# A change to a kernel

A Trainium2 kernel in raw Bass for eight cores. Each change is traced through the code before it is run; then its result is given, and at the end why.

## The inputs

From the reference program:

~~~python
D_MODEL = 4096
BATCH = 4
SEQ = 2048
DEPTH = 1
DEC_BATCH = 128
DEC_SEQ = 4
PAST_LEN = 16384
PAGE_SIZE = 128
N_MEM = 256
D_POOL = 3 * D_MODEL // 8
D_CONV = 3 * D_MODEL // 8
D_XATTN = D_MODEL - D_POOL - D_CONV
N_XHEADS = 4
XHEAD_DIM = D_XATTN // N_XHEADS
POOL_WINDOWS = (2, 4, 8, 16)
N_POOL_GROUPS = len(POOL_WINDOWS)
POOL_GROUP = D_POOL // N_POOL_GROUPS
POOL_STATE = max(POOL_WINDOWS) - 1
CONV_WIDTH = 31
CONV_STATE = CONV_WIDTH - 1
D_IN = 2 * D_POOL + 3 * D_CONV + 2 * D_XATTN
EPS = 1e-6
kernel_name = "pool_conv_memory_hybrid_step"
def setup_inputs(seed: int = 0) -> dict:
    key = jax.random.key(seed)
    ks = jax.random.split(key, 24)
    f32 = jnp.float32
    nrm = lambda k, shape, scale: jax.random.normal(k, shape, f32) * scale
    return {
        "x_prompt": nrm(ks[0], (BATCH, SEQ, D_MODEL), 1.0),
        "mem_prompt": nrm(ks[1], (BATCH, N_MEM, D_MODEL), 1.0),
        "x_sample": nrm(ks[2], (DEC_BATCH, DEC_SEQ, D_MODEL), 1.0),
        "cache_mem_k": nrm(ks[3], (DEPTH, DEC_BATCH, N_MEM, N_XHEADS, XHEAD_DIM), 1.0),
        "cache_mem_v": nrm(ks[4], (DEPTH, DEC_BATCH, N_MEM, N_XHEADS, XHEAD_DIM), 1.0),
        "state_pool": nrm(ks[5], (DEPTH, DEC_BATCH, POOL_STATE, D_POOL), 1.0),
        "state_conv": nrm(ks[6], (DEPTH, DEC_BATCH, CONV_STATE, D_CONV), 0.5),
        "norm_g": 1.0 + nrm(ks[7], (DEPTH, D_MODEL), 0.02),
        "mem_norm_g": 1.0 + nrm(ks[8], (DEPTH, D_MODEL), 0.02),
        "w_in": nrm(ks[9], (DEPTH, D_MODEL, D_IN), D_MODEL ** -0.5),
        "w_mem_k": nrm(ks[10], (DEPTH, D_MODEL, D_XATTN), D_MODEL ** -0.5),
        "w_mem_v": nrm(ks[11], (DEPTH, D_MODEL, D_XATTN), D_MODEL ** -0.5),
        "w_pool": nrm(ks[12], (DEPTH, N_POOL_GROUPS, POOL_GROUP, POOL_GROUP), POOL_GROUP ** -0.5),
        "pool_scale": 1.0 + nrm(ks[13], (DEPTH, D_POOL), 0.02),
        "w_dw": nrm(ks[14], (DEPTH, CONV_WIDTH, D_CONV), CONV_WIDTH ** -0.5),
        "b_dw": nrm(ks[15], (DEPTH, D_CONV), 0.01),
        "conv_ln_g": 1.0 + nrm(ks[16], (DEPTH, D_CONV), 0.02),
        "conv_ln_b": nrm(ks[17], (DEPTH, D_CONV), 0.01),
        "w_pw": nrm(ks[18], (DEPTH, D_CONV, D_CONV), D_CONV ** -0.5),
        "w_out": nrm(ks[19], (DEPTH, D_MODEL, D_MODEL), D_MODEL ** -0.5),
        "final_norm_g": 1.0 + nrm(ks[20], (D_MODEL,), 0.02),
    }
~~~

## The kernel

This version passes the check below. Parts that the changes do not touch are left out, as marked.

~~~python
import contextlib
import collections
import numpy as np
import concourse.bass as bass
import concourse.mybir as mybir
from concourse.bass_utils import run_bass_kernel_spmd
F32 = mybir.dt.float32
BF16 = mybir.dt.bfloat16
AF = mybir.ActivationFunctionType
ALU = mybir.AluOpType
AX = mybir.AxisListType
ENGS = ("pe", "act", "dve", "pool", "sp")
NCORES = 8
D = 4096
NPR = 1024
NH = 32
NS = 64
NT = NPR + NH + NS
# ... lines 19 to 21 left out
C_G, C_MG, C_PSC, C_BDW, C_LNG, C_LNB, C_WDW, C_INV, C_END = 0, 32, 64, 76, 88, 100, 112, 484, 548
U_U, U_GA, U_V, U_GG, U_GB, U_Q, U_GC = 0, 12, 24, 36, 48, 60, 68
NSLOT = 6
# ... lines 25 to 39 left out
class Sched:
# ... lines 41 to 60 left out
    def _sem(self, key):
        if key not in self.sems:
            self.sems[key] = self.stack.enter_context(self.nc.semaphore("s%d" % self.nsem))
# ... lines 64 to 71 left out
    def deps(self, eng, r, w):
        need = {}
        def add(ev):
            key, val, src = ev
            if src == eng and eng == "pe":
                return
            if val > need.get(key, 0):
                need[key] = val
        for b in r:
            for ev in b.w:
                add(ev)
            if b.psum:
                for ev in b.r:
                    if ev[2] != eng:
                        add(ev)
        for b in w:
            for o in [b] + b.alias:
                for ev in o.w:
                    add(ev)
                for ev in o.r:
                    add(ev)
        for key, val in need.items():
            self._wait(eng, key, val)
# ... lines 95 to 102 left out
    def op(self, eng, fn, r=(), w=(), wa=(), t=0.0):
        self.deps(eng, r, tuple(w) + tuple(wa))
        key = ("eng", eng)
        sem = self._sem(key)
        self.cnt[key] += 1
        fn(self.h[eng]).then_inc(sem, 1)
        self._mark((key, self.cnt[key], eng), r, w, wa)
        self.t[eng] += t
    def dma(self, eng, fn, r=(), w=(), wa=(), sembuf=None):
        self.deps(eng, r, tuple(w) + tuple(wa))
        sb = sembuf or (w[0] if w else r[0])
        if sb.dsem is None:
            self.nbuf += 1
            sb.dsem = ("dma", sb.name, self.nbuf)
        sem = self._sem(sb.dsem)
        self.cnt[sb.dsem] += 16
        fn(self.h[eng]).then_inc(sem, 16)
        self._mark((sb.dsem, self.cnt[sb.dsem], "dma"), r, w, wa)
# ... lines 121 to 125 left out
def build_program(loads_rec=None):
# ... lines 127 to 131 left out
    x_d = din("x", [NT, D])
    mem_d = din("mem", [256, D])
# ... lines 134 to 137 left out
    cs_d = din("consts", [128, C_END])
    id_d = din("ident", [128, 128])
# ... lines 140 to 154 left out
    with contextlib.ExitStack() as st:
        S = Sched(nc, st)
        ntile = [0]
        def raw(name, off, shape, dt):
            ntile[0] += 1
            n = 1
            for s_ in shape:
                n *= s_
            size = n * (4 if dt is F32 else 2)
            assert off % 32 == 0 and BASE + off + size <= TOP, (name, off, size, TOP - BASE)
            return nc.alloc_sbuf_tensor_at("%s_%d" % (name, ntile[0]), [128] + list(shape), dt, offset=BASE + off), size
        def at(name, off, shape, dt):
            t, size = raw(name, off, shape, dt)
            return t, S.buf(name, [(off, off + size)])
        HTS = 32 * NT * 2
        HT, _ = raw("HT", 0, [32, NT], BF16)
        HTb = [S.buf("HT%d" % i, [(kc * NT * 2 + i * 256, kc * NT * 2 + min(NT, i * 128 + 128) * 2) for kc in range(32)])
# ... lines 172 to 174 left out
        slots = [at("slot", o + 4096 * i, [2048], BF16) for i in range(NSLOT)]
        o += 4096 * NSLOT
        CS, CSb = at("CS", o, [C_END], F32)
        o += 2208
        IDB, IDb = at("IDB", o, [128], BF16)
        o += 256
        ONES, ONb = at("ONES", o, [128], BF16)
        o += 256
        NST, _ = raw("NST", o, [36], F32)
        NSTb = [S.buf("NST%d" % i) for i in range(11)]
        o += 160
        R = o
        R_SS = R + 26112
        R_YB = R + 34816
        R_AT = R + 73984
        R_Q = R + 87040
        R_EA = R + 99200
        R_HI = R + 107904
        R_LO = R + 110080
        R_END = R + 112000
        CCA = [at("CCA", R + 2176 * j, [W], BF16) for j in range(12)]
        SS, SSb = at("SS", R_SS, [W], F32)
        QS, _ = raw("QS", R_SS + 4352, [W], F32)
# ... lines 198 to 201 left out
        def y_tile(j, p):
            oo = R_YB + 4352 * p
            return (raw("YB", oo, [W], F32)[0],
                    [S.buf("YB%d_0" % j, [(oo, oo + 2048)]), S.buf("YB%d_1" % j, [(oo + 2048, oo + 4096)]),
                     S.buf("YB%d_2" % j, [(oo + 4096, oo + 4352)])])
        for j in range(12):
            t, tb = y_tile(j, j % 9)
            YB.append(t)
            YBb.append(tb)
        YF3 = [y_tile(j, 9 + j) for j in range(3)]
        EU, _ = raw("EU", R_AT, [EUW], F32)
        EUp = S.buf("EUp", [(R_AT, R_AT + 4224)])
        EUs = S.buf("EUs", [(R_AT + 4224, R_AT + 5440)])
        TW = [at("TW", R_AT + 5440 * (1 + i), [EUW], F32) for i in range(2)]
        SGt, SGtb = at("SGt", R_AT + 5440 * 2, [W], F32)
        PL = [at("PL", R_AT + 16320 + 2176 * i, [W], BF16) for i in range(3)]
        WP, WPb = at("WP", R_AT + 22848, [3, 384], BF16)
        T16, T16b = at("T16", R_AT + 25152, [16], F32)
        EA, EAb = [], []
        for i in range(2):
            EA.append(raw("EA", R_EA + 4224 * i, [NH + NPR], F32)[0])
            EAb.append([S.buf("EA%d" % i, [(R_EA + 4224 * i, R_EA + 4224 * i + 4224)])])
        ESA, ESAb = at("ESA", R_EA + 8448, [16, 34], F32)
        SQ, SQb = at("SQ", R_EA + 10624, [544], F32)
        SGS = [at("SGS", R_END + 1024 + 256 * i, [NS], F32) for i in range(2)]
        HM, _ = raw("HM", R_YB + 5 * 4352, [32, 256], BF16)
# ... lines 228 to 239 stand in the diff
        QC, _ = raw("QC", q_off[7], [1, W], BF16)
        Qt = [QA[:, c, :] for c in range(5)] + [QB[:, 0, :], QB[:, 1, :], QC[:, 0, :]]
        Qb = [[S.buf("Q%d_%d" % (c, i), [(q_off[c] + 256 * i, q_off[c] + min(2176, 256 * i + 256))]) for i in range(9)] for c in range(8)]
        MU, MUb = at("MU", R_EA, [W], F32)
        RS, RSb = at("RS", R_EA + 4352, [W], F32)
        HI, HIb = at("HI", R_HI, [W], BF16)
        LO, LOb = at("LO", R_LO, [W], BF16)
        LNX = [at("LNX", R_SS + 2176 * POS[j], [W], BF16) for j in range(12)]
        CCB = [at("CCB", R + 52224 + 2176 * j, [W], BF16) for j in range(12)]
        c_off = [R + 80512] + q_off[0:7]
        CCC = [at("CCC", c_off[c], [W], BF16) for c in range(8)]
        SGB, SGBb = at("SGB", R + 82688, [W], F32)
        KT, KTb = at("KT", R_EA, [8, 256], BF16)
        PB, PBb = at("PB", R_EA + 4096, [4, 256], BF16)
        OS, OSb = at("OS", R_EA + 6144, [8, NS], F32)
        SM = [at("SM", R_EA + 8192 + 64 * i, [16], F32) for i in range(4)]
        PTS, PTSb = at("PTS", R + 97920, [8, NS], BF16)
# ... lines 257 to 262 left out
        YT = [at("YT", R + 82688 + 2048 * i, [512], F32) for i in range(2)]
        YT += [at("YT", 65536 + 2048 * i, [512], F32) for i in range(2)]
        JK, JKb = at("JK", 65536 + 4096, [512], BF16)
        SSQ, _ = raw("SSQ", 65536 + 5120, [9, 8], F32)
# ... lines 267 to 270 left out
        FG, FGb = at("FG", slot_o, [D], F32)
        PZ = [st.enter_context(nc.psum_tensor("pz%d" % i, [128, 1024], F32)) for i in range(3)]
        PS = [st.enter_context(nc.psum_tensor("ps%d" % i, [128, 512], F32)) for i in range(2)]
        PZ16 = [t.bitcast(BF16) for t in PZ]
        PS16 = [t.bitcast(BF16) for t in PS]
        PZb = [S.buf("pz%d" % i, [(i * 4096, i * 4096 + 4096)], True) for i in range(3)]
        PSb = [S.buf("ps%d" % i, [(12288 + i * 2048, 14336 + i * 2048)], True) for i in range(2)]
        PO = [(PZ[i // 2][:, (i % 2) * 512:(i % 2) * 512 + 512], S.buf("po%d" % i, [(i * 2048, i * 2048 + 2048)], True))
              for i in range(6)]
        PO += [(PS[i][:, :], S.buf("po%d" % (6 + i), [(12288 + i * 2048, 14336 + i * 2048)], True)) for i in range(2)]
        rot = {"pz": 0, "ps": 0}
        def pz():
            i = rot["pz"] % 3
            rot["pz"] += 1
            return i
        def ps():
            i = rot["ps"] % 2
            rot["ps"] += 1
            return i
# ... lines 290 to 302 stand in the diff
                s = free_slots.popleft()
                load_slot[k] = s
                n = 1536 if name == "pw" else 2048
                S.dma("pool", lambda e: e.dma_start(out=slots[s][0][:, 0:n], in_=LD[name][i]), w=[slots[s][1]])
        def w_get(name, i):
            k = wst["get"]
            wst["get"] += 1
            if recording:
                rec.append((name, i))
                return k % NSLOT
            assert loads[k] == (name, i) and k in load_slot, (k, loads[k], name, i)
            return load_slot[k]
# ... lines 315 to 321 stand in the diff
        def mm(out, lhsT, rhs, start, stop, r, w):
            n = 1
            for s_ in rhs.shape[1:]:
                n *= s_
            S.op("pe", lambda e: e.matmul(out, lhsT=lhsT, rhs=rhs, start=start, stop=stop), r=r, w=w, t=max(64, n) / 2400 + 0.0025)
        def sync_est(eng):
            S.t[eng] = max(S.t[eng], S.t["pe"])
        def act(out, in_, func, r, w, n, wa=(), **kw):
            S.op("act", lambda e: e.activation(out=out, in_=in_, func=func, **kw), r=r, w=w, wa=wa, t=n / 1200 + 0.25)
        def acopy(out, in_, r, w, n, wa=()):
            S.op("act", lambda e: e.copy(out=out, in_=in_), r=r, w=w, wa=wa, t=n / 1200 + 0.2)
        def tt(out, a, b, op, r, w, n, wa=()):
            S.op("dve", lambda e: e.tensor_tensor(out=out, in0=a, in1=b, op=op), r=r, w=w, wa=wa, t=n / 960 + 0.13)
        def ts(out, a, s1, s2, op0, op1, r, w, n, wa=()):
            if s2 is None:
                S.op("dve", lambda e: e.tensor_scalar(out=out, in0=a, scalar1=s1, scalar2=None, op0=op0), r=r, w=w, wa=wa, t=n / 960 + 0.13)
            else:
                S.op("dve", lambda e: e.tensor_scalar(out=out, in0=a, scalar1=s1, scalar2=s2, op0=op0, op1=op1), r=r, w=w, wa=wa,
                     t=n / 960 + 0.13)
        def stt(out, a, s, b, op0, op1, r, w, n, wa=()):
            S.op("dve", lambda e: e.scalar_tensor_tensor(out=out, in0=a, scalar=s, in1=b, op0=op0, op1=op1), r=r, w=w, wa=wa,
                 t=n / 960 + 0.13)
        bg = collections.deque()
        done = set()
        def bg_run(until):
            while bg and S.t["dve"] < until:
                try:
                    next(bg[0][1])
                except StopIteration:
                    done.add(bg[0][0])
                    bg.popleft()
        def bg_need(name):
            while bg and name not in done:
                try:
                    next(bg[0][1])
# ... lines 357 to 372 stand in the diff
                 r=[nb], w=[nb])
            S.op("dve", lambda e: e.reciprocal(out=NST[0:rows, 24 + i:25 + i], in_=NST[0:rows, 12 + i:13 + i]), r=[nb], w=[nb])
            S.op("act", lambda e: e.activation(out=xn[0:rows, 0:2048], in_=xt[0:rows, 0:2048], func=AF.Copy, scale=NST[0:rows, 24 + i:25 + i]),
# ... lines 376 to 385 stand in the diff
                    k = pz()
                    t16, tb = PZ16[k], PZb[k]
# ... lines 388 to 395 stand in the diff
                    r=[tb, CSb], wa=[dstb], t=1.2)
        SEGB = [HTb[0:4], HTb[4:8], HTb[8:9]]
        def seg_ops(sl, half, seg, lo, zi, si, rhsb):
            view = slots[sl][0][:, :].rearrange("p (k n) -> p k n", k=16)
            for k in range(16):
                kc = half * 16 + k
                for sg in seg:
                    if sg < 2:
                        out, a, b, tb = PZ[zi][:, sg * 512:(sg + 1) * 512], sg * 512, sg * 512 + 512, PZb[zi]
                    else:
                        out, a, b, tb = PS[si][:, 0:NT - lo], lo, NT, PSb[si]
                    mm(out, view[:, k, :], HT[:, kc, a:b], kc == 0, kc == 31, [slots[sl][1]] + SEGB[sg], [tb])
        def unit(idx, lo):
            zi, si = pz(), ps()
            for half in range(2):
                sl = w_get("in", 2 * idx + half)
                seg_ops(sl, half, (0, 1, 2), lo, zi, si, None)
                w_release(sl)
            bg_run(S.t["pe"] - 2.0)
            sync_est("dve")
# ... lines 416 to 434 stand in the diff
            wc = C_WDW + j * 31
            tmp = SQ[:, 0:496].rearrange("p (s k) -> p s k", s=16)
            ys = YB[j][:, NPR:W].rearrange("p (s r) -> p s r", s=16)
            for t_ in range(4):
                tt(tmp, ESA[:, :, t_:t_ + 31], CS[:, wc:wc + 31][:, None, :].broadcast_to([128, 16, 31]), ALU.mult, [ESAb, CSb], [SQb], 496)
                S.op("dve", lambda e, t_=t_: e.tensor_reduce(out=ys[:, :, t_:t_ + 1], in_=tmp, axis=AX.X, op=ALU.add),
                     r=[SQb], w=[YBb[j][2]], t=0.65)
            ts(ys, ys, col(C_BDW + j), None, ALU.add, None, [YBb[j][2], CSb], [YBb[j][2]], NS)
# ... lines 443 to 448 stand in the diff
        def sq_add(j, h):
            a, b = h * 544, h * 544 + 544
            if j == 0:
                S.op("dve", lambda e: e.tensor_copy(out=QS[:, a:b], in_=SQ[:]), r=[SQb], w=[QSb[h]], t=0.6)
            else:
                tt(QS[:, a:b], QS[:, a:b], SQ[:], ALU.add, [SQb, QSb[h]], [QSb[h]], 544)
        def conv_gen(j):
            b = j % 2
            wc = C_WDW + j * 31
            for k in range(31):
                for h in range(2):
                    o_ = YB[j][:, h * 512:(h + 1) * 512]
                    i_ = EA[b][:, 2 + k + h * 512:2 + k + h * 512 + 512]
                    if k == 0:
                        ts(o_, i_, col(wc), col(C_BDW + j), ALU.mult, ALU.add, [EAb[b][0], CSb], [YBb[j][h]], 400)
                    else:
                        stt(o_, i_, col(wc + k), o_, ALU.mult, ALU.add, [EAb[b][0], CSb, YBb[j][h]], [YBb[j][h]], 512)
# ... lines 466 to 475 left out
            if j < 3:
                S.dma("sp", lambda e: e.dma_start(out=y_d[128 * j:128 * j + 128, 0:W], in_=YB[j][:]), r=YBb[j], w=[spb[j]])
            yield
        spb = [S.buf("sp%d" % j) for j in range(3)]
        def eus_load(j):
            S.dma("sp", lambda e: e.dma_start(out=EU[:, NH + NPR:], in_=spin_d[j]), w=[EUs])
        def u_evac(j, zi, si):
            g = j // 3
            wdt = POOLW[g]
            es = EU[:, NH + NPR:].rearrange("p (s r) -> p s r", s=16)
            acopy(EU[:, 0:NH], PS[si][:, 0:NH], [PSb[si]], [EUp], NH)
            acopy(es[:, :, 15:19], PS[si][:, NH:NH + NS].rearrange("p (s r) -> p s r", s=16), [PSb[si]], [], NS, wa=[EUs])
            acopy(EU[:, NH:NH + NPR], PZ[zi][:, :], [PZb[zi]], [], NPR, wa=[EUp])
            S.dma("sp", lambda e: e.dma_start(out=pss_d[j], in_=EU[:, NH + NPR:]), r=[EUs])
            S.dma("sp", lambda e: e.dma_start(out=psp_d[j], in_=EU[:, NH + NPR - 15:NH + NPR]), r=[EUp])
            sync_est("dve")
            S.t["dve"] += 1.0
            src, srcb = EU, [EUp, EUs]
            for l in range(1, g + 2):
                off = 1 << (l - 1)
                lo = (1 << l) - 1
                d_, db_ = TW[l % 2]
                tt(d_[:, lo:EUW], src[:, lo:EUW], src[:, lo - off:EUW - off], ALU.add, srcb, [db_], EUW)
                src, srcb = d_, [db_]
            pl, plb = PL[j % 3]
            stt(pl[:, 0:NPR], src[:, NH:NH + NPR], 1.0 / wdt, EU[:, NH:NH + NPR], ALU.mult, ALU.subtract, srcb + [EUp], [plb], NPR)
            ic = C_INV + g * 16
            tt(T16[:], src[:, NH:NH + 16], CS[:, ic:ic + 16], ALU.mult, srcb + [CSb], [T16b], 16)
            tt(pl[:, 0:16], T16[:], EU[:, NH:NH + 16], ALU.subtract, [T16b, EUp], [plb], 16)
            stt(pl[:, NPR:W].rearrange("p (s r) -> p s r", s=16), src[:, NH + NPR:].rearrange("p (s r) -> p s r", s=16)[:, :, 15:19],
                1.0 / wdt, es[:, :, 15:19], ALU.mult, ALU.subtract, srcb + [EUs], [plb], NS)
            if j < 11:
                eus_load(j + 1)
        def wp_load(g):
            S.dma("pool", lambda e: e.dma_start(out=WP[:].rearrange("p a b -> p (a b)"), in_=w_pool_d[g]), w=[WPb])
        def ga_evac(j, zi, si):
            act(SGt[:, NPR:W], PS[si][:, 0:NS], AF.Silu, [PSb[si]], [SGtb], NS)
            act(SGt[:, 0:NPR], PZ[zi][:, :], AF.Silu, [PZb[zi]], [], NPR, wa=[SGtb])
        def mix(j):
            g, dj = j // 3, j % 3
            z, s = pz(), ps()
            for cc in range(3):
                for sg, (a, b) in enumerate(((0, 512), (512, 1024), (1024, W))):
                    out, tb = (PZ[z][:, a:b], PZb[z]) if sg < 2 else (PS[s][:, 0:NS], PSb[s])
                    mm(out, WP[:, cc, dj * 128:(dj + 1) * 128], PL[cc][0][:, a:b], cc == 0, cc == 2, [WPb, PL[cc][1]], [tb])
            sync_est("dve")
            stt(CCA[j][0][:, NPR:W], PS[s][:, 0:NS], col(C_PSC + j), SGt[:, NPR:W], ALU.mult, ALU.mult, [PSb[s], SGtb, CSb], [CCA[j][1]], NS)
            stt(CCA[j][0][:, 0:NPR], PZ[z][:, :], col(C_PSC + j), SGt[:, 0:NPR], ALU.mult, ALU.mult, [PZb[z], SGtb, CSb], [CCA[j][1]], NPR)
# ... lines 524 to 526 left out
        def k_unit(c):
            z = pz()
            for half in range(2):
                sl = w_get("mk", 2 * c + half)
                view = slots[sl][0][:, :].rearrange("p (k n) -> p k n", k=16)
                for k in range(16):
                    kc = half * 16 + k
                    mm(PZ[z][:, 0:256], view[:, k, :], HM[:, kc, :], kc == 0, kc == 31, [slots[sl][1]] + HMb, [PZb[z]])
                w_release(sl)
            kst, kb = KST[nkst[0] % 2]
            nkst[0] += 1
            acopy(kst[:], PZ[z][:, 0:256], [PZb[z]], [kb], 256)
            S.dma("sp", lambda e: e.dma_start(out=mk_d[c], in_=kst[:]), r=[kb], wa=[mkb], sembuf=kb)
        def v_unit(v):
            z = pz()
            for q in range(4):
                sl = w_get("mv", 4 * v + q)
                view = slots[sl][0][:, :].rearrange("p (k n) -> p k n", k=8)
                for k in range(8):
                    kc = q * 8 + k
                    for m in range(2):
                        mm(PZ[z][:, m * 512:m * 512 + 256], HM[:, kc, m * 128:(m + 1) * 128], view[:, k, :], kc == 0, kc == 31,
                           [slots[sl][1], HMb[m]], [PZb[z]])
                w_release(sl)
            for m in range(2):
                kst, kb = KST[nkst[0] % 2]
                nkst[0] += 1
                acopy(kst[:], PZ[z][:, m * 512:m * 512 + 256], [PZb[z]], [kb], 256)
# ... lines 555 to 621 stand in the diff
        def flush_mix():
            while pend:
                mix(pend.pop(0))
        def run_unit(kind, i):
            if TRACE:
                print("%8.1f dve %8.1f bg %d  %s %d" % (S.t["pe"], S.t["dve"], len(bg), kind, i))
            if kind == "u":
                flush_mix()
                u_evac(i, *unit(U_U + i, NPR))
            elif kind == "ga":
                z = unit(U_GA + i, NPR + NH)
                flush_mix()
                ga_evac(i, *z)
                pend.append(i)
            elif kind == "k":
                k_unit(i)
            elif kind == "v":
                v_unit(i)
            elif kind == "gg":
                gg_evac(i, *unit(U_GG + i, NPR))
                flush_mix()
            elif kind == "q":
                q_unit(i)
            elif kind == "vv":
                z = unit(U_V + i, NPR)
                flush_mix()
                v_evac(i, *z)
        def q_unit(c):
            zi, si = unit(U_Q + c, NPR + NH)
            acopy(Qt[c][:, NPR:W], PS[si][:, 0:NS], [PSb[si]], [Qb[c][8]], NS)
            acopy(Qt[c][:, 0:NPR], PZ[zi][:, :], [PZb[zi]], Qb[c][0:8], NPR)
        def pair(j):
            run_unit("gg", j)
            run_unit("vv", j)
        def idle(j):
            return j < 2 or "conv%d" % (j - 2) in done
        def stats():
            zz = []
            for src, sbs in ((SS, [SSb]), (QS, QSb)):
                z, s = pz(), ps()
                zz.append((z, s))
                acopy(HI[:], src[:], sbs, [HIb], W)
                tt(LO[:], src[:], HI[:], ALU.subtract, sbs + [HIb], [LOb], W)
                for part, pb in ((HI, HIb), (LO, LOb)):
                    for sg, (a, b) in enumerate(((0, 512), (512, 1024), (1024, W))):
                        out, tb = (PZ[z][:, a:b], PZb[z]) if sg < 2 else (PS[s][:, 0:NS], PSb[s])
                        mm(out, ONES[:], part[:, a:b], part is HI, part is LO, [ONb, pb], [tb])
            (z, s), (z2, s2) = zz
            ts(MU[:, NPR:W], PS[s][:, 0:NS], 1.0 / 1536, None, ALU.mult, None, [PSb[s]], [MUb], NS)
            ts(MU[:, 0:NPR], PZ[z][:, :], 1.0 / 1536, None, ALU.mult, None, [PZb[z]], [], NPR, wa=[MUb])
            tt(RS[:], MU[:], MU[:], ALU.mult, [MUb], [RSb], W)
            stt(RS[:, NPR:W], PS[s2][:, 0:NS], 1.0 / 1536, RS[:, NPR:W], ALU.mult, ALU.subtract, [PSb[s2], RSb], [RSb], NS)
            stt(RS[:, 0:NPR], PZ[z2][:, :], 1.0 / 1536, RS[:, 0:NPR], ALU.mult, ALU.subtract, [PZb[z2], RSb], [RSb], NPR)
        def ln_gen(js, first):
            if first:
                act(RS[:], RS[:], AF.Sqrt, [RSb], [RSb], W, scale=1.0, bias=EPS)
                S.op("dve", lambda e: e.reciprocal(out=RS[:], in_=RS[:]), r=[RSb], w=[RSb], t=7.0)
                yield
            for j in js:
                y, yb = YF3[j] if j < 3 else (YB[j], YBb[j])
                tt(y[:], y[:], MU[:], ALU.subtract, yb + [MUb], yb, W)
# ... lines 683 to 692 stand in the diff
            if ready is None and "conv11" in done:
                ready = S.t["dve"] + 8
            if ready is not None and S.t["pe"] >= ready:
                ready = 1e9
                stats()
                bg.append(("ln0", ln_gen((9, 10, 11, 3, 4, 5, 6, 7, 8), True)))
                if back:
                    bg.append(("ln1", ln_gen((0, 1, 2), False)))
# ... lines 701 to 703 left out
            elif kl:
                for _ in range(2):
                    if kl:
                        run_unit(*kl.popleft())
                if al:
                    run_unit(*al.popleft())
            elif al:
                run_unit(*al.popleft())
            else:
                if not back:
                    back = True
                    flush_mix()
                    for i in range(3):
                        S.dma("sp", lambda e, i=i: e.dma_start(out=YF3[i][0][:], in_=y_d[128 * i:128 * i + 128, 0:W]), r=[spb[i]], w=YF3[i][1])
                    if ready == 1e9:
                        bg.append(("ln1", ln_gen((0, 1, 2), False)))
# ... lines 720 to 724 left out
                run_unit("q", ql.popleft())
        assert ready == 1e9
        bg_need("ln1")
        S.dma("pool", lambda e: e.dma_start(out=KT[:], in_=mk_d.rearrange("c p m -> p c m")), r=[mkb], w=[KTb])
        def softmax(z, k):
            sm, smb = SM[k % 4]
            tv = PZ[z][:, :].rearrange("p (h n) -> p h n", h=4)
            S.op("dve", lambda e: e.tensor_reduce(out=sm[:, 0:4], in_=tv, axis=AX.X, op=ALU.max), r=[PZb[z]], w=[smb], t=1.2)
            ts(sm[:, 4:8], sm[:, 0:4], -1.0 / 16, None, ALU.mult, None, [smb], [smb], 4)
            for h in range(4):
                act(tv[:, h, :], tv[:, h, :], AF.Exp, [PZb[z], smb], [], 256, wa=[PZb[z], smb], scale=1.0 / 16, bias=sm[:, 4 + h:5 + h],
                    accum_out=sm[:, 8 + h:9 + h])
            S.op("dve", lambda e: e.reciprocal(out=sm[:, 12:16], in_=sm[:, 8:12]), r=[smb], w=[smb], t=0.1)
            tt(PB[:], tv, sm[:, 12:16][:, :, None].broadcast_to([128, 4, 256]), ALU.mult, [PZb[z], smb], [PBb], 1024)
        def p_transpose():
            z = pz()
            tv = PZ16[z][:, 0:1024].rearrange("p (k n) -> p k n", k=8)
            for h in range(4):
                for mc in range(2):
                    S.op("pe", lambda e, h=h, mc=mc: e.transpose(out=tv[:, 2 * h + mc, :], in_=PB[:, h, mc * 128:(mc + 1) * 128],
                                                                 identity=IDB[:]), r=[PBb, IDb], w=[PZb[z]], t=0.06)
            return tv, PZb[z]
        def qk_prompt(ti):
            z = pz()
            for h in range(4):
                for ec in range(2):
                    c = 2 * h + ec
                    mm(PZ[z][:, h * 256:(h + 1) * 256], Qt[c][:, ti * 128:(ti + 1) * 128], KT[:, c, :], ec == 0, ec == 1,
                       [Qb[c][ti], KTb], [PZb[z]])
            softmax(z, ti)
        def tr_prompt(ti):
            tv, tb = p_transpose()
            a, b = ti * 128, ti * 128 + 128
            acopy(QA[:, :, a:b], tv[:, 0:5, :], [tb], [Qb[c][ti] for c in range(5)], 640)
            acopy(QB[:, :, a:b], tv[:, 5:7, :], [tb], [Qb[c][ti] for c in (5, 6)], 256)
            acopy(QC[:, :, a:b], tv[:, 7:8, :], [tb], [Qb[7][ti]], 128)
        def qk_sample(q):
            z = pz()
            for jj in range(4):
                s_ = 4 * q + jj
                w0 = NPR + (4 * s_ if s_ < 8 else 4 * s_ - 28)
                sl = w_get("ck", s_)
                view = slots[sl][0][:, :].rearrange("p (c m) -> p c m", c=8)
# ... lines 768 to 774 left out
        def tr_sample(q):
            tv, tb = p_transpose()
# ... lines 777 to 781 left out
        def pv_sample(q):
            z = pz()
            for jj in range(4):
                s_ = 4 * q + jj
                sl = w_get("cv", s_)
                view = slots[sl][0][:, :].rearrange("p (m e) -> p m e", m=2)
# ... lines 788 to 794 left out
        for j in range(12):
            zi, si = unit(U_GB + j, NPR + NH)
# ... lines 797 to 800 left out
            sl = w_get("pw", j)
            view = slots[sl][0][:, 0:1536].rearrange("p (k n) -> p k n", k=12)
            z, s = pz(), ps()
            for kc in range(12):
                for sg, (a, b) in enumerate(((0, 512), (512, 1024), (1024, W))):
                    out, tb = (PZ[z][:, a:b], PZb[z]) if sg < 2 else (PS[s][:, 0:NS], PSb[s])
# ... lines 807 to 816 left out
        def wo_load():
# ... lines 818 to 820 left out
            t, tb = wo_free.popleft()
# ... lines 822 to 837 left out
        for c in range(8):
            b = c % 2
            zi, si = unit(U_GC + c, NPR + NH)
# ... lines 841 to 852 left out
        OT = [(128 * i, 128 * i, 128) for i in range(8)] + [(NPR, NPR + NH, NS)]
# ... lines 854 to 857 left out
        def xr_load():
# ... lines 859 to 863 left out
            t0, x0, rows = OT[ti]
# ... lines 865 to 868 left out
        def yf_load():
# ... lines 870 to 874 left out
            t0, x0, rows = OT[ti]
            S.dma("sp", lambda e: e.dma_start(out=YF[m % 6][0][0:rows, :], in_=y_d[t0:t0 + rows, p * 1024:(p + 1) * 1024]),
                  r=[ydb[ti]], w=[YF[m % 6][1]])
        for n, (blk, ti) in enumerate(order):
            t0, x0, rows = OT[ti]
# ... lines 880 to 887 left out
            for q in range(4):
                t, tb = wo_list[4 * blk + q]
                for k in range(8):
                    kc = 8 * q + k
# ... lines 892 to 898 left out
            if not last:
                S.dma("sp", lambda e: e.dma_start(out=y_d[t0:t0 + rows, blk * 512:(blk + 1) * 512], in_=yt[0:rows, :]),
                      r=[yb], wa=[ydb[ti]], sembuf=yb)
# ... lines 902 to 906 left out
            else:
# ... lines 908 to 914 left out
                def put(src, sb_, c0, c1):
                    S.dma("sp", lambda e: e.dma_start(out=y_d[t0:t0 + rows, c0:c1], in_=src[0:rows, 0:c1 - c0]), r=[sb_], sembuf=sb_)
# ... lines 917 to 933 left out
def _host_inputs(inp):
# ... lines 935 to 940 left out
    sp = np.zeros((128, 1536, 19), np.float32)
# ... lines 942 to 965 left out
    for c in range(NCORES):
        b, half = c // 2, c % 2
# ... lines 968 to 986 left out
def kernel(**inputs):
# ... lines 988 to 993 left out
    R = res.results
# ... lines 995 to 1002 left out
    for c in range(NCORES):
        b, half = c // 2, c % 2
# ... lines 1005 to 1017 left out
~~~

## The check

Each version is built for the chip and then run in the instruction-level simulator with its race detector on. The run must end, and the outputs must be finite and agree with the reference within bounds. A version can fail by a data race, a semaphore race, a deadlock, NaN or inf, wrong values, a read of memory that it has not written, or a refusal by the build. The simulator fills memory that was never written with NaN and refuses most reads of bytes that still belong to an earlier tile.

## Change 1, to the kernel above

~~~diff
--- before.py
+++ after.py
@@ -228,12 +228,13 @@
         HMb = [S.buf("HM%d" % i, [(R_YB + 5 * 4352 + kc * 512 + i * 256, R_YB + 5 * 4352 + kc * 512 + i * 256 + 256)
                                   for kc in range(32)]) for i in range(2)]
         KST = [at("KST", R_END, [256], F32), at("KST", R_YB + 5 * 4352 + 16384, [256], F32)]
-        XT = [at("XT", R, [D], F32), at("XT", R + 16384, [D], F32)]
+        XT = [at("XT", R, [D], F32), at("XT", R + 16384, [D], F32), at("XT", R_YB + 5 * 4352, [D], F32)]
         XN, XNb = [], []
-        for i, oo in enumerate((R_YB + 4352, R_YB + 3 * 4352)):
+        for i, oo in enumerate((R_YB + 4352, R_YB + 3 * 4352, R_AT + 5440)):
             XN.append(raw("XN", oo, [D], BF16)[0])
             XNb.append([S.buf("XN%d_%d" % (i, h), [(oo + 4096 * h, oo + 4096 * h + 4096)]) for h in range(2)])
         IDF, IDFb = at("IDF", R_AT, [128], F32)
+        slots += [at("slot", R_AT + 13632 + 4096 * i, [2048], BF16) for i in range(2)]
         q_off = [R_Q + 2176 * c for c in range(5)] + [R_HI, R_LO, R + 78336]
         QA, _ = raw("QA", q_off[0], [5, W], BF16)
         QB, _ = raw("QB", q_off[5], [2, W], BF16)
@@ -290,13 +291,13 @@
         recording = loads_rec is None
         rec = []
         loads = loads_rec or []
-        wst = {"issue": 0, "get": 0}
-        free_slots = collections.deque(range(NSLOT))
+        wst = {"issue": 0, "get": 0, "limit": 0}
+        free_slots = collections.deque((0, 1, 2, 3, NSLOT, NSLOT + 1, 4, 5))
         load_slot = {}
         def w_fill():
             if recording:
                 return
-            while free_slots and wst["issue"] < len(loads):
+            while free_slots and wst["issue"] < min(len(loads), wst["limit"]):
                 k = wst["issue"]
                 wst["issue"] += 1
                 name, i = loads[k]
@@ -315,7 +316,8 @@
         def w_release(s):
             if recording:
                 return
-            free_slots.append(s)
+            if s < NSLOT:
+                free_slots.append(s)
             w_fill()
         def col(c):
             return CS[:, c:c + 1]
@@ -357,16 +359,17 @@
                 except StopIteration:
                     done.add(bg[0][0])
                     bg.popleft()
-        S.dma("sp", lambda e: e.dma_start(out=CS[:], in_=cs_d), w=[CSb])
-        S.dma("sp", lambda e: e.dma_start(out=IDF[:], in_=id_d), w=[IDFb])
-        S.op("dve", lambda e: e.tensor_copy(out=IDB[:], in_=IDF[:]), r=[IDFb], w=[IDb])
         S.op("dve", lambda e: e.memset(ONES[:], 1.0), w=[ONb])
-        def norm_load(i, src, rows):
-            b = i % 2
-            S.dma("sp", lambda e: e.dma_start(out=XT[b][0][0:rows, :], in_=src), w=[XT[b][1]])
-        def norm_scale(i, rows):
-            b = i % 2
-            xt, xtb, xn, xnb, nb = XT[b][0], XT[b][1], XN[b], XNb[b], NSTb[i]
+        ORD = (8, 0, 1, 2, 3, 4, 5, 6, 7, 9, 10)
+        TILES = [(x_d[128 * i:min(NT, 128 * i + 128), :], min(NT - 128 * i, 128)) for i in range(9)]
+        TILES += [(mem_d[0:128, :], 128), (mem_d[128:256, :], 128)]
+        def norm_load(n):
+            if n < 11:
+                src, rows = TILES[ORD[n]]
+                S.dma("sp", lambda e: e.dma_start(out=XT[n % 3][0][0:rows, :], in_=src), w=[XT[n % 3][1]])
+        def norm_scale(n):
+            i, rows = ORD[n], TILES[ORD[n]][1]
+            xt, xtb, xn, xnb, nb = XT[n % 3][0], XT[n % 3][1], XN[(n + n // 9) % 3], XNb[(n + n // 9) % 3], NSTb[i]
             S.op("act", lambda e: e.activation(out=xn[0:rows, :], in_=xt[0:rows, :], func=AF.Square, accum_out=NST[0:rows, i:i + 1]),
                  r=[xtb], w=[xnb[0], xnb[1], nb])
             S.op("act", lambda e: e.activation(out=NST[0:rows, 12 + i:13 + i], in_=NST[0:rows, i:i + 1], func=AF.Sqrt, scale=1.0 / D, bias=EPS),
@@ -376,10 +379,16 @@
                  r=[xtb, nb], w=[xnb[0]])
             S.op("dve", lambda e: e.tensor_scalar(out=xn[0:rows, 2048:4096], in0=xt[0:rows, 2048:4096], scalar1=NST[0:rows, 24 + i:25 + i],
                                                   scalar2=None, op0=ALU.mult), r=[xtb, nb], w=[xnb[1]], t=2.2)
-        def norm_transpose(i, rows, gcol, dst, dstb, c0, small):
-            b = i % 2
-            for q in range(4):
-                if small:
+            norm_load(n + 3)
+        def norm_transpose(n, qs):
+            i, rows = ORD[n], TILES[ORD[n]][1]
+            xn, xnb = XN[(n + n // 9) % 3], XNb[(n + n // 9) % 3]
+            if i < 9:
+                gcol, dst, dstb, c0 = C_G, HT, HTb[i], 128 * i
+            else:
+                gcol, dst, dstb, c0 = C_MG, HM, HMb[i - 9], (i - 9) * 128
+            for q in qs:
+                if i < 9:
                     k = ps()
                     t16, tb = PS16[k], PSb[k]
                 else:
@@ -388,8 +397,8 @@
                 tv = t16[:, 0:1024].rearrange("p (k n) -> p k n", k=8)
                 for k in range(8):
                     kc = q * 8 + k
-                    S.op("pe", lambda e, k=k, kc=kc, tv=tv: e.transpose(out=tv[:, k, 0:rows], in_=XN[b][0:rows, kc * 128:(kc + 1) * 128],
-                                                                        identity=IDB[0:rows, 0:rows]), r=[XNb[b][q // 2], IDb], w=[tb], t=0.06)
+                    S.op("pe", lambda e, k=k, kc=kc, tv=tv: e.transpose(out=tv[:, k, 0:rows], in_=xn[0:rows, kc * 128:(kc + 1) * 128],
+                                                                        identity=IDB[0:rows, 0:rows]), r=[xnb[q // 2], IDb], w=[tb], t=0.06)
                 S.op("dve", lambda e, q=q, tv=tv: e.tensor_tensor(
                     out=dst[:, q * 8:(q + 1) * 8, c0:c0 + rows], in0=tv[:, :, 0:rows],
                     in1=CS[:, gcol + q * 8:gcol + q * 8 + 8][:, :, None].broadcast_to([128, 8, rows]), op=ALU.mult),
@@ -416,19 +425,27 @@
             return zi, si
         def esa_load(j):
             S.dma("sp", lambda e: e.dma_start(out=ESA[:].rearrange("p s r -> p (s r)"), in_=scin_d[j]), w=[ESAb])
+        def gg_small(j, si):
+            b = j % 2
+            act(EA[b][:, 0:NH], PS[si][:, 0:NH], AF.Sigmoid, [PSb[si]], [EAb[b][0]], NH)
+            act(SGS[b][0][:], PS[si][:, NH:NH + NS], AF.Sigmoid, [PSb[si]], [SGS[b][1]], NS)
+        def gg_main(j, zi):
+            b = j % 2
+            act(EA[b][:, NH:NH + NPR], PZ[zi][:, :], AF.Sigmoid, [PZb[zi]], [], NPR, wa=[EAb[b][0]])
         def gg_evac(j, zi, si):
-            b = j % 2
             if j >= 2:
                 bg_need("conv%d" % (j - 2))
-            act(EA[b][:, 0:NH], PS[si][:, 0:NH], AF.Sigmoid, [PSb[si]], [EAb[b][0]], NH)
-            act(SGS[b][0][:], PS[si][:, NH:NH + NS], AF.Sigmoid, [PSb[si]], [SGS[b][1]], NS)
-            act(EA[b][:, NH:NH + NPR], PZ[zi][:, :], AF.Sigmoid, [PZb[zi]], [], NPR, wa=[EAb[b][0]])
-        def v_evac(j, zi, si):
+            gg_small(j, si)
+            gg_main(j, zi)
+        def v_small(j, si):
             b = j % 2
             ea = EAb[b][0]
             tt(EA[b][:, 0:NH], PS[si][:, 0:NH], EA[b][:, 0:NH], ALU.mult, [PSb[si], ea], [], NH, wa=[ea])
             tt(ESA[:, :, 30:34], PS[si][:, NH:NH + NS].rearrange("p (s r) -> p s r", s=16),
                SGS[b][0][:].rearrange("p (s r) -> p s r", s=16), ALU.mult, [PSb[si], SGS[b][1]], [ESAb], NS)
+        def v_main(j, zi):
+            b = j % 2
+            ea = EAb[b][0]
             tt(EA[b][:, NH:], PZ[zi][:, :], EA[b][:, NH:], ALU.mult, [PZb[zi], ea], [], NPR, wa=[ea])
             S.dma("sp", lambda e: e.dma_start(out=css_d[j], in_=ESA[:].rearrange("p s r -> p (s r)")), r=[ESAb])
             S.dma("sp", lambda e: e.dma_start(out=csp_d[j], in_=EA[b][:, NH + NPR - 30:NH + NPR]), r=[ea])
@@ -443,6 +460,9 @@
             if j < 11:
                 esa_load(j + 1)
             bg.append(("conv%d" % j, conv_gen(j)))
+        def v_evac(j, zi, si):
+            v_small(j, si)
+            v_main(j, zi)
         def sq_half(j, h):
             a, b = h * 544, h * 544 + 544
             act(SQ[:], YB[j][:, a:b], AF.Square, YBb[j], [SQb], 544)
@@ -555,67 +575,88 @@
                 S.dma("sp", lambda e, m=m, kst=kst: e.dma_start(out=mv_d[m * 128:(m + 1) * 128, v * 256:(v + 1) * 256], in_=kst[:]),
                       r=[kb], wa=[mvb], sembuf=kb)
         mkb, mvb = S.buf("mk"), S.buf("mv")
-        TILES = [(x_d[128 * i:min(NT, 128 * i + 128), :], min(NT - 128 * i, 128)) for i in range(9)]
-        TILES += [(mem_d[0:128, :], 128), (mem_d[128:256, :], 128)]
-        nload = [0]
-        def stage_load():
-            i = nload[0]
-            nload[0] += 1
-            if i < 11:
-                norm_load(i, *TILES[i])
-        def tile_T(i):
-            norm_scale(i, TILES[i][1])
-            stage_load()
-            if i == 0 and not recording:
-                S.deps("pool", [XT[0][1]], [])
-                w_fill()
-            if i < 9:
-                norm_transpose(i, TILES[i][1], C_G, HT, HTb[i], 128 * i, True)
+        def w_gate(n, upto):
+            S.deps("pool", [XT[n % 3][1]], [])
+            wst["limit"] = upto
+            w_fill()
+        norm_load(0)
+        S.dma("sp", lambda e: e.dma_start(out=CS[:], in_=cs_d), w=[CSb])
+        S.dma("sp", lambda e: e.dma_start(out=IDF[:], in_=id_d), w=[IDFb])
+        S.op("dve", lambda e: e.tensor_copy(out=IDB[:], in_=IDF[:]), r=[IDFb], w=[IDb])
+        S.deps("sp", [CSb], [])
+        norm_load(1)
+        S.deps("sp", [XT[0][1]], [])
+        norm_load(2)
+        FIRST = (U_GG, U_V, U_GG + 1)
+        fs = {}
+        rot["pz"] = 3
+        def piece(u, a, b):
+            if u not in fs:
+                fs[u] = [w_get("in", 2 * FIRST[u] + h) for h in range(2)]
+            if b == NT:
+                k = ps()
+                out, tb = PS[k][:, 0:NT - a], PSb[k]
             else:
-                norm_transpose(i, 128, C_MG, HM, HMb[i - 9], (i - 9) * 128, False)
-        stage_load()
-        stage_load()
+                k = None
+                out, tb = PZ[u][:, a:b], PZb[u]
+            for kc in range(32):
+                sl = fs[u][kc // 16]
+                view = slots[sl][0][:, :].rearrange("p (k n) -> p k n", k=16)
+                mm(out, view[:, kc % 16, :], HT[:, kc, a:b], kc == 0, kc == 31, [slots[sl][1]] + HTb[a // 128:(b + 127) // 128], [tb])
+            return k
+        def whole(n):
+            norm_scale(n)
+            norm_transpose(n, range(4))
+        whole(0)
+        esa_load(0)
+        whole(1)
+        w_gate(2, 2)
+        whole(2)
+        norm_scale(3)
+        norm_transpose(3, (0, 1))
+        w_gate(4, 4)
+        piece(0, 0, 256)
+        norm_transpose(3, (2, 3))
+        gg_small(0, piece(0, NPR, NT))
+        norm_scale(4)
+        norm_transpose(4, range(4))
+        piece(0, 256, 512)
+        w_gate(6, 6)
+        piece(1, 0, 256)
+        piece(1, 256, 512)
+        v_small(0, piece(1, NPR, NT))
+        whole(5)
+        whole(6)
+        piece(0, 512, 768)
+        piece(1, 512, 768)
+        w_gate(8, 8)
+        gg_small(1, piece(2, NPR, NT))
+        piece(2, 0, 256)
+        norm_scale(7)
+        norm_transpose(7, (0, 1))
+        piece(2, 256, 512)
+        norm_transpose(7, (2, 3))
+        piece(2, 512, 768)
+        norm_scale(8)
+        norm_transpose(8, (0, 1))
+        piece(0, 768, 896)
+        norm_transpose(8, (2, 3))
+        piece(1, 768, 896)
+        piece(2, 768, 896)
+        wst["limit"] = 1 << 30
+        for u in range(3):
+            piece(u, 896, 1024)
+            for sl in fs[u]:
+                w_release(sl)
+            if u == 0:
+                gg_main(0, 0)
+            elif u == 1:
+                v_main(0, 1)
+            else:
+                gg_main(1, 2)
         wp_load(0)
-        esa_load(0)
-        first = [("in", 2 * u + h) for u in (U_GG, U_V, U_U) for h in range(2)]
-        z3 = [0, 1, 2]
-        rot["pz"] = 3
-        fs = []
-        def first_seg(u, seg, lo, zi, si):
-            for half in range(2):
-                seg_ops(fs[2 * u + half], half, (seg,), lo, zi, si, None)
-        for i in range(4):
-            tile_T(i)
-        fs += [w_get(*f) for f in first]
-        first_seg(0, 0, NPR, 0, 0)
-        tile_T(4)
-        first_seg(1, 0, NPR, 1, 1)
-        tile_T(5)
-        first_seg(2, 0, NPR, 2, 0)
-        tile_T(6)
-        tile_T(7)
-        first_seg(0, 1, NPR, 0, 0)
-        tile_T(8)
         eus_load(0)
-        first_seg(1, 1, NPR, 1, 1)
-        first_seg(2, 1, NPR, 2, 0)
-        first_seg(0, 2, NPR, 0, 0)
-        for s_ in fs[0:2]:
-            w_release(s_)
-        gg_evac(0, 0, 0)
-        first_seg(1, 2, NPR, 1, 1)
-        for s_ in fs[2:4]:
-            w_release(s_)
-        sync_est("dve")
-        v_evac(0, 1, 1)
-        first_seg(2, 2, NPR, 2, 0)
-        for s_ in fs[4:6]:
-            w_release(s_)
-        u_evac(0, 2, 0)
-        rot["ps"] = 1
-        tile_T(9)
-        tile_T(10)
-        S.t["dve"] = S.t["pe"]
+        S.t["dve"] = S.t["pe"] + 7.0
         a_units = [(k, 3 * g + i) for g in range(4) for k in ("u", "ga") for i in range(3)]
         kv_units = [("k", c) for c in range(8)] + [("v", v) for v in range(4)]
         pend = []
@@ -683,10 +724,14 @@
                 tt(y[:], y[:], RS[:], ALU.mult, yb + [RSb], yb, W)
                 act(LNX[j][0][:], y[:], AF.Silu, yb + [CSb], [LNX[j][1]], W, scale=col(C_LNG + j), bias=col(C_LNB + j))
                 yield
-        al = collections.deque(a_units[1:])
+        run_unit("vv", 1)
+        for n in (9, 10):
+            norm_scale(n)
+            norm_transpose(n, range(4))
+        al = collections.deque(a_units)
         kl = collections.deque(kv_units)
         ql = collections.deque(range(8))
-        j = 1
+        j = 2
         ready = None
         back = False
         while j < 12 or al or kl or ql:
~~~

### Trace

1. The hunks in order.
 - Buffers: a third `XT` at R_YB+21760, a third `XN` at R_AT+5440, and two extra slots (6, 7) at R_AT+13632.
 - Slot order becomes (0,1,2,3,6,7,4,5), with a `limit` on issued loads.
 - `w_release` drops slots 6 and 7.
 - The norm runs in order `ORD` (x tile 8 first), with `XT[n % 3]` and `XN[(n + n//9) % 3]`; transposes split by `qs`.
 - `gg_evac` and `v_evac` are split into small (PS) and main (PZ) halves.
 - The prologue now computes gg0, v0 and gg1 in pieces of PZ banks. u0 moves back to `al`.
 - `vv 1` runs before mem tiles 9 and 10, and j starts at 2.

2. Layout in bytes from R.
 - XT0 is 0..16384, XT1 is 16384..32768, XT2 is 56576..72960.
 - KST1 starts at 72960, exactly where XT2 ends.
 - XN0 is 39168..47360, XN1 47872..56064, XN2 79424..87616.
 - Slot 6 is 87616..91712 and slot 7 is 91712..95808.
 - WP starts at 96832, EA at 99200 and ESA at 107648. IDF is 73984..74496, EUs 78208..79424.
 - Nothing used in the prologue overlaps. XT2 shares its bytes with HM, and slots 6 and 7 share theirs with SGt, PL and the Q tiles. No address lies past the old maximum, so no space sum is needed.

3. Do later writers of shared bytes wait? `deps` walks `[b] + b.alias` for writes. The alias construction is in lines left out, but the new tiles come through the same `at` and `S.buf` with real ranges. PL writes wait for the PE reads of slots 6 and 7. HM writes wait for the ACT and DVE reads of XT2. All are traced after those reads.

4. XT rotation. `norm_scale(n)` ends with `norm_load(n + 3)`, which writes the same XT after its last reader. Loads 0, 1, 2 come first; n=0 issues load 3 into XT0, n=7 issues load 10 into XT1, and n=8 asks for 11, which `if n < 11` stops. XT2 therefore last holds n=8, and HM is first written at n=9. Closed.

5. XN rotation for n=0..10 is 0,1,2,0,1,2,0,1,2,1,2. `vv 1` puts YB1 (39168..43520) over XN0 before n=9. Tiles 9 and 10 use XN1 and XN2, so no live XN is lost; n=6 was XN0's last user, and `w=[YBb[j][2]]` waits for its transposes.

6. Does each piece read finished HT columns?
 - Tile 8 is n=0, with 1120-1024 = 96 rows; the load, scale, transpose and multiply all use 0:96.
 - `piece(0, 0, 256)` needs tiles 0 and 1 (n=1, 2): done.
 - 256..512 needs n=3, 4: both complete, the split of n=3 included.
 - 512..768 needs n=5, 6: done. 768..896 needs n=7, and its q 2,3 come first.
 - 896..1024 needs n=8, finished before any such piece.
 - The NPR piece uses `HTb[8:9]`, since (1120+127)//128 = 9.

7. Two accumulation groups share bank 0 of PZ0: columns 0..256 and then 256..512. The second `start` clears the whole bank's written-bits. The Trainium skill's PSUM page says that only bits are cleared, not data, and an open group is what suffers. `piece` runs all 32 matmuls before returning, so the first group is closed. The same holds for 512..768, 768..896 and 896..1024 in the second bank. Output widths fit one bank.

8. PS use. `piece` with b == NT takes `ps()` like the transposes; the rotation picks the other bank and `PSb` orders reuse. `gg_small(0, ...)` is traced right after its piece. `v_small(0)` reads EA0's first 32 columns and SGS0, both written by `gg_small(0)`. `gg_main` then fills 32..1056, and `v_main(0)` multiplies there. ESA was loaded by `esa_load(0)` and columns 30:34 by `v_small` before the css DMA. PZ0, PZ1 and PZ2 match u=0, 1, 2.

9. Weight loads. Limit 2 issues loads 0, 1 to slots 0, 1; limit 4 issues 2, 3; limit 6 issues 4, 5 to slots 6, 7; limit 8 issues 6, 7 to slots 4, 5. Gets: piece(0) takes 0, 1 after gate 4, piece(1) takes 2, 3 after gate 6, piece(2) takes 4, 5 after gate 8. Each is in `load_slot`. Releasing slots 0, 1 after raising the limit issues loads 8, 9. Slots 6 and 7 never return, so SGt and PL never collide with a later load. Six slots circulate as before. The recording pass returns `k % NSLOT`, a valid index.

10. Can a gate hang? `w_gate(8, 8)` waits for load 8 in XT2, traced at `norm_scale(5)`. Gate 4 names XT1 after load 4, and gate 6 names XT0 after load 6. Every wait names an event already traced, and SP's waits on CS and XT0 are for earlier DMAs. No cycle forms. Completions are full counts of 16 on a semaphore owned by one buffer, and the next write to that buffer waits for the previous one.

11. Does conv0 destroy mem tile n=10 in XT1 before it is read? SS (26112..30464) and most of QS lie in XT1, and conv0 is queued before `norm_scale(10)`. Only `bg_run` inside `unit` for vv 1 can advance it. That unit adds 32 × (0.2158 × 2 + 0.0425) ≈ 15.2 to the PE estimate. `until` is then start + 13.2, while `dve` begins at start + 7.0, leaving about 6.2. The printed loop alone costs about 41 (31 taps × two ops of about 0.66). With yields among the taps, about five taps run, touching only YB0 (34816..39168). The yields inside lines 466-475 are left out. A generator meant to fill PE gaps needs them, and the +7.0 fits that purpose. `v_evac(1)` calls no `bg_need`. The read of XT1 therefore comes before any square sum.

12. The mem transposes use `pz()`: vv 1 takes PZ0 (rot 3), then the rotation goes 1, 2, 0. PZ1 and PZ2 were evacuated by `v_main(0)` and `gg_main(1, 2)`, and `PZb` makes the PE wait. The HM parts are written before any k unit.

13. Unit accounting. `al` now holds all of `a_units`, so u0 is done once; gg 0, gg 1, v 0 and vv 1 are done once, and j=2 continues. `esa_load(1)` follows conv0's sample reads and the css DMA before `v_small(1)`. `eus_load(0)` and `wp_load(0)` precede u0; EU and TW share bytes with IDF and XN2, ordered by alias. Whether a left-out line iterates over `slots` for the output weights cannot be told.

14. Forecast: a pass. The riskiest access is `norm_scale(10)` reading XT1 while conv0 is queued, closed by the budget of 6.2 against about 41, granted yields in the left-out lines. The early reuse of YB1 over XN0 is closed by the `n // 9` shift.

Verdict before the run: it passes the check (chance of passing: 84 in 100).

### Result

The version passed the check. It also gave the right result on a Trainium2 chip.

## Why change 1 passed

A near version read memory that it had not written, or went out of bounds:

~~~text
RuntimeError: Attempt to read data for sbuf tensor YB_27_69 (id: 32) accessed memory that's potentially conflicting with
  - XN_62_104 (line 165, 
~~~

From that version to this one:

~~~diff
--- before.py
+++ after.py
@@ -370,5 +370,5 @@
         def norm_scale(n):
             i, rows = ORD[n], TILES[ORD[n]][1]
-            xt, xtb, xn, xnb, nb = XT[n % 3][0], XT[n % 3][1], XN[n % 3], XNb[n % 3], NSTb[i]
+            xt, xtb, xn, xnb, nb = XT[n % 3][0], XT[n % 3][1], XN[(n + n // 9) % 3], XNb[(n + n // 9) % 3], NSTb[i]
             S.op("act", lambda e: e.activation(out=xn[0:rows, :], in_=xt[0:rows, :], func=AF.Square, accum_out=NST[0:rows, i:i + 1]),
                  r=[xtb], w=[xnb[0], xnb[1], nb])
@@ -383,5 +383,5 @@
         def norm_transpose(n, qs):
             i, rows = ORD[n], TILES[ORD[n]][1]
-            xn, xnb = XN[n % 3], XNb[n % 3]
+            xn, xnb = XN[(n + n // 9) % 3], XNb[(n + n // 9) % 3]
             if i < 9:
                 gcol, dst, dstb, c0 = C_G, HT, HTb[i], 128 * i
@@ -657,5 +657,4 @@
         wp_load(0)
         eus_load(0)
-        S.op("dve", lambda e: e.memset(ONES[:], 1.0), w=[ONb])
         S.t["dve"] = S.t["pe"] + 7.0
         a_units = [(k, 3 * g + i) for g in range(4) for k in ("u", "ga") for i in range(3)]
~~~

The tightest place is the new order `run_unit("vv", 1)` before `for n in (9, 10)`. `v_main(1)` writes the sample columns `YB[1][:, NPR:W]`, bytes 43264 to 43520 from R. No printed line writes them again until `v_main(10)` reuses the bytes for `YB[10]`, since the taps of `conv_gen` cover only columns 0 to 1024.

With `XN[n % 3]`, n=9 takes `XN[0]`, 39168 to 47360, which covers them. The Square and the `tensor_scalar` of columns 2048 to 4096 write over them (the Copy ends at 43264). These writes wait through the aliases, so they are ordered; they still destroy live sums. The message fits: counting the printed allocations in order gives YB_27 as `YB[1]` and XN_62 as `XN[0]`, if the left-out lines before them allocate nothing. The reader is likely conv1's later square or sum of that tile; the lines of `conv_gen` that would call it are left out.

With `(n + n // 9) % 3`, n=9 takes `XN[1]` (47872 to 56064, the YB 3 and 4 bytes, unwritten then) and n=10 takes `XN[2]` (79424 to 87616). The old kernel ran `tile_T(9)` and `tile_T(10)` when only `v_evac(0)` had run, and `YB[0]` ends at 39168.

The rule comes from the code and the message: alias waits order accesses but do not keep a value. The near version on the chip: not run.

The trace in hindsight. The forecast was right. Step 5 decided it, with the right rotation 0,1,2,0,1,2,0,1,2,1,2 and the right bytes. Step 5 is incomplete: it asks whether a live XN is lost to YB1, while the value at stake is YB1's sample part under a later XN0 write; nor does it check what lies under XN1 at n=9, which is YB 3 and 4, not yet written.

Step 11 recounts correctly (15.2, 13.2, 6.2, about 41) but rests on left-out yields. Steps 3 and 13 rest on left-out lines too: the alias construction and any later loop over `slots`. The pass settles these doubts for this run.

To carry over. When a change moves a scratch user after a unit that starts filling an overlapping tile, list the bytes already written and still to be read, and compute the scratch index for each late trip; alias waits will order the overwrite, not prevent it.
